# A change to a kernel

A Trainium2 kernel in raw Bass. Each change is traced through the code before it is run; then its result is given, and at the end why.

## The inputs

From the reference program:

~~~python
D_MODEL = 2048
BATCH = 1
SEQ = 256
DEPTH = 1
RMS_EPS = 1e-6
ATTN_HEADS = 16
ATTN_HEAD_DIM = 128
Q_LORA = 512
KV_LORA = 256
IDX_HEADS = 16
IDX_DIM = 64
INDEX_TOPK = 256
Q_BLOCK = 128
SSM_EXPAND = 2
SSM_INNER = SSM_EXPAND * D_MODEL
SSM_HEAD_DIM = 64
SSM_HEADS = SSM_INNER // SSM_HEAD_DIM
SSM_GROUPS = 8
SSM_HEADS_PER_GROUP = SSM_HEADS // SSM_GROUPS
SSM_STATE = 128
SSM_CONV = 4
SSM_CONV_DIM = SSM_INNER + 2 * SSM_GROUPS * SSM_STATE
SSM_CHUNK = 256
PEER_HEADS = 8
PEER_NKEYS = 128
PEER_EXPERTS = PEER_NKEYS * PEER_NKEYS
PEER_KEY_DIM = 128
PEER_TOPK = 16
PEER_BLOCK = 128
IN_WIDTHS = (Q_LORA, KV_LORA, IDX_DIM, IDX_HEADS, SSM_INNER, SSM_CONV_DIM, SSM_HEADS, D_MODEL, D_MODEL)
IN_WIDTH = sum(IN_WIDTHS)
IN_OFFSETS = tuple(int(o) for o in np.cumsum(IN_WIDTHS)[:-1])
kernel_name = "hybrid_dsa_mamba2_peer_block"
_drawn_inputs = setup_inputs
def setup_inputs(seed: int = 0) -> dict:
    key = jax.random.key(seed)
    ks = jax.random.split(key, 26)
    L = DEPTH
    f32 = jnp.float32
    def nrm(k, shape, fan_in):
        return jax.random.normal(k, shape, f32) * (fan_in ** -0.5)
    def gain(k, n):
        return 1.0 + 0.02 * jax.random.normal(k, (L, n), f32)
    dt0 = jnp.exp(jax.random.uniform(ks[13], (L, SSM_HEADS), f32, minval=float(np.log(1e-3)), maxval=float(np.log(1e-1))))
    return {
        "x": jax.random.normal(ks[0], (BATCH, SEQ, D_MODEL), f32),
        "g_norm1": gain(ks[1], D_MODEL),
        "w_in": nrm(ks[2], (L, D_MODEL, IN_WIDTH), D_MODEL),
        "g_cq": gain(ks[3], Q_LORA),
        "g_ckv": gain(ks[4], KV_LORA),
        "w_uq": nrm(ks[5], (L, Q_LORA, ATTN_HEADS * ATTN_HEAD_DIM), Q_LORA),
        "w_ukv": nrm(ks[6], (L, KV_LORA, ATTN_HEADS * 2 * ATTN_HEAD_DIM), KV_LORA),
        "g_qn": gain(ks[7], ATTN_HEAD_DIM),
        "g_kn": gain(ks[8], ATTN_HEAD_DIM),
        "w_iq": nrm(ks[9], (L, Q_LORA, IDX_HEADS * IDX_DIM), Q_LORA),
        "w_o_attn": nrm(ks[10], (L, ATTN_HEADS * ATTN_HEAD_DIM, D_MODEL), ATTN_HEADS * ATTN_HEAD_DIM),
        "conv_w": nrm(ks[11], (L, SSM_CONV, SSM_CONV_DIM), SSM_CONV),
        "conv_b": 0.02 * jax.random.normal(ks[12], (L, SSM_CONV_DIM), f32),
        "dt_bias": dt0 + jnp.log(-jnp.expm1(-dt0)),
        "a_log": jnp.log(jax.random.uniform(ks[14], (L, SSM_HEADS), f32, minval=1.0, maxval=16.0)),
        "d_skip": 1.0 + 0.1 * jax.random.normal(ks[15], (L, SSM_HEADS), f32),
        "g_ssm": gain(ks[16], SSM_INNER),
        "w_o_ssm": nrm(ks[17], (L, SSM_INNER, D_MODEL), SSM_INNER),
        "w_out": nrm(ks[18], (L, D_MODEL, D_MODEL), D_MODEL),
        "g_norm2": gain(ks[19], D_MODEL),
        "w_peer_q": nrm(ks[20], (L, D_MODEL, PEER_HEADS * 2 * PEER_KEY_DIM), D_MODEL),
        "peer_keys": nrm(ks[21], (L, PEER_HEADS, 2, PEER_NKEYS, PEER_KEY_DIM), PEER_KEY_DIM),
        "peer_u": nrm(ks[22], (L, PEER_EXPERTS, D_MODEL), D_MODEL),
        "peer_v": nrm(ks[23], (L, PEER_EXPERTS, D_MODEL), PEER_HEADS),
    }
def setup_inputs(seed=0):
    import zlib
    import numpy as np
    out = dict(_drawn_inputs(seed))
    spreads = {}
    factors = {'g_cq': 3.142,
     'g_ckv': 5.605,
     'g_qn': 6.281,
     'g_kn': 7.519,
     'g_ssm': 16.726,
     'conv_b': 3.958,
     'g_norm2': 7.468}
    for name, (base, spread) in spreads.items():
        noise = np.random.default_rng([zlib.crc32(name.encode()), seed]).standard_normal(out[name].shape)
        drawn = base * np.exp(spread * noise) if base else spread * noise
        out[name] = __import__('jax').numpy.asarray(drawn.astype(out[name].dtype))
    for name, factor in factors.items():
        out[name] = (out[name] * factor).astype(out[name].dtype)
    return out
~~~

## The kernel

This version passes the check below. Parts that the changes do not touch are left out, as marked.

~~~python
from contextlib import ExitStack
import concourse.bass as bass
from concourse import mybir
ALU = mybir.AluOpType
ACT = mybir.ActivationFunctionType
AX = mybir.AxisListType
# ... lines 7 to 12 stand in the diff
PIECE_KC = 2
RING = 4
AHEAD = RING - 1
# ... lines 16 to 21 stand in the diff
EPS = 1e-6
RSQRT_MAGIC = float(0x5F3759DF)
class Steps:
    def __init__(self, eng, sem):
        self.eng, self.sem, self.n, self.offset = eng, sem, 0, 0
    def mark(self, instruction):
        instruction.then_inc(self.sem, 1)
        self.n += 1
        return self.n
    def wait(self, n=None):
        self.eng.wait_ge(self.sem, self.offset + (self.n if n is None else n))
    def wait_apart(self, passed):
        self.wait()
        self.eng.sem_inc(passed, 1)
    def enter(self, index, per_trip, first=0):
        self.n -= first * per_trip
        self.start, self.per = self.n, per_trip
        self.offset, self.first = index * per_trip, first
# ... lines 40 to 42 left out
def hybrid_block(nc, x, g_norm1, w_in, g_cq, g_ckv, w_uq, w_ukv, g_qn, g_kn, w_iq, w_o_attn,
                 conv_w, conv_b, dt_bias, a_log, d_skip, g_ssm, w_o_ssm, w_out,
                 g_norm2, w_peer_q, peer_keys, peer_u, peer_v, out):
    T, D = x.shape[1], x.shape[2]
    NT = T // P
    KC = D // P
# ... lines 49 to 54 left out
    SH = dt_bias.shape[1]
    INNER = g_ssm.shape[1]
    SG = 8
    GH = SH // SG
    SHD = INNER // SH
# ... lines 60 to 63 left out
    PH = peer_keys.shape[1]
    NK = peer_keys.shape[3]
    PK = 16
# ... lines 67 to 76 left out
    KP = KC // PIECE_KC
# ... lines 78 to 88 left out
    G_P = 4 * KP
    n_wout = n_ssm + SG * G_P
    n_pq = n_wout + 4 * KP
    n_all = n_pq + 4 * KP
# ... lines 93 to 96 left out
    top = [(nc.sbuf_base + 63) // 64 * 64]
    most = [0]
    def sb(name, shape, dtype=F32):
        size = 4
        for s in shape[1:]:
            size *= s
        t = nc.alloc_sbuf_tensor_at(name, shape, dtype, offset=top[0])
        top[0] += (size + 31) // 32 * 32
        most[0] = max(most[0], top[0])
        return t
# ... lines 107 to 125 left out
    r_act = top[0]
    act_hi = sb("act_hi", [P, KC, T], F32R)
    act_lo = sb("act_lo", [P, KC, T], F32R)
    w_raw = sb("w_raw", [P, RING, PIECE_KC, BANK])
    w_hi = sb("w_hi", [P, RING, PIECE_KC, BANK], F32R)
    w_lo = sb("w_lo", [P, RING, PIECE_KC, BANK], F32R)
    conv_g = sb("conv_g", [P, TAPS + 1, 4])
    r_bc = top[0]
    bc_t = sb("bc_t", [P, 2 * SG, T])
    r_after_bc = top[0]
    attn_hi = sb("attn_hi", [P, HEADS, T], F32R)
    attn_lo = sb("attn_lo", [P, HEADS, T], F32R)
    r_after_attn = top[0]
# ... lines 139 to 160 left out
    top[0] = r_qi
# ... lines 162 to 164 left out
    top[0] = r_attn_end
# ... lines 166 to 168 left out
    top[0] = r_after_bc
    x_sb = sb("x_sb", [P, NT, D])
    x_junk = sb("x_junk", [P, D])
    rows = sb("rows", [P, 3, P])
    cqn = sb("cqn", [P, NT, QL])
    assert top[0] <= r_after_attn
    top[0] = r_attn_end
    ckvn = sb("ckvn", [P, NT, KVL])
    kidx2 = sb("kidx2", [P, NT, 2, IDXD])
    sp = sb("sp", [P, 8, NT * SH])
    x_junk2 = sb("x_junk2", [P, D])
    qi_lo = sb("qi_lo", [P, IDXH * IDXD // P, T], F32R)
    top[0] = r_after_bc
# ... lines 182 to 184 left out
    r_after_y = top[0]
# ... lines 186 to 202 left out
    UNITS = NT * PH
    top[0] = r_after_y
    x1 = sb("x1", [P, NT, D])
    r_keys = top[0]
    keys = sb("keys", [P, 2 * PH, P])
    top[0] = r_keys
    h2 = sb("h2", [P, NT, D])
    keys_t = sb("keys_t", [P, 2 * PH, NK])
    r_late = top[0]
    top[0] = r_bc
# ... lines 213 to 216 left out
    top[0] = r_after_bc
# ... lines 218 to 229 left out
    g_max = sb("g_max", [P, UNITS])
    g_sum = sb("g_sum", [P, UNITS])
    g_inv = sb("g_inv", [P, UNITS])
    eid = sb("eid", [P, UNITS, PK], U32)
    gate = sb("gate", [P, UNITS, PK])
    dots = sb("dots", [P, 2, PK])
# ... lines 236 to 243 stand in the diff
    top[0] = r_ident_end
    cand = sb("cand", [P, 2, PK, PK])
    pick = sb("pick", [P, 2, PK, PK])
    assert top[0] <= r_consts
    top[0] = r_act
    u_slots = sb("u_slots", [P, U_RING, D])
    r_v = top[0]
    v_slots = sb("v_slots", [P, V_RING, D])
    assert r_v == r_act + 2 * KC * T * 4 and 2 * D * 4 == RING * PIECE_KC * BANK * 4
    assert U_RING * D * 4 <= 2 * KC * T * 4
    assert top[0] <= r_after_bc and most[0] <= nc.sbuf_usable_end, most[0]
    with ExitStack() as ctx:
        def sem(name):
            return ctx.enter_context(nc.semaphore(name))
        acc = [ctx.enter_context(nc.psum_tensor(f"acc{i}", [P, 2, BANK], F32)) for i in "AB"]
        A, B = acc
        small = ctx.enter_context(nc.psum_tensor("small", [P, 2, BANK], F32))
        pair_d = ctx.enter_context(nc.psum_tensor("pair_d", [P, 2, BANK], F32))
        raw_landed = [sem(f"raw_landed{i}") for i in range(RING)]
        hi_split = sem("hi_split")
        lo_split = sem("lo_split")
        w_used = sem("w_used")
        acc_free_act = sem("acc_free_act")
        acc_free_dve = sem("acc_free_dve")
        small_full = sem("small_full")
        small_free_act = sem("small_free_act")
# ... lines 270 to 278 left out
        pool_passed = sem("pool_passed")
# ... lines 280 to 322 left out
        h2_ready = sem("h2_ready")
        unit_ids = sem("unit_ids")
        top_ready = sem("top_ready")
        gate_exp = sem("gate_exp")
        u_landed = [sem(f"u_landed{i}") for i in range(U_RING)]
        v_landed = [sem(f"v_landed{i}") for i in range(V_RING)]
        u_free = sem("u_free")
# ... lines 330 to 332 left out
        gelued = sem("gelued")
        weighed = sem("weighed")
        scaled = sem("scaled")
# ... lines 336 to 341 stand in the diff
        U_idx = U_first + 4
        U_cum = U_idx + IDXH
        U_attn = U_cum + 1
# ... lines 345 to 348 left out
        G_U, G_ACT, G_DVE = 4, 2, 2
        sf_act_g, sf_dve_g = sf_act_j + J * J_ACT, sf_dve_j + J * J_DVE
        U_late = U_ssm + SG * G_U
        sf_act_l, sf_dve_l = sf_act_g + SG * G_ACT, sf_dve_g + SG * G_DVE
# ... lines 353 to 358 left out
        af_dve_l, af_act_l = af_dve_g + 5 * SG, af_act_g + 2 * SG
# ... lines 360 to 368 left out
        def top_units(u):
            return range(2 * u, 2 * u + 2) if u < 8 else range(0)
# ... lines 371 to 377 left out
        def v_freed(r):
            return v_groups(r if r < V_IN_U else r + U_RING)
        def v_slot(n):
            if V_IN_U <= n < V_IN_U + U_RING:
                return u_slots[:, n - V_IN_U, :]
            return v_slots[:, v_ring(n) % V_RING, :]
        def v_landing(n):
# ... lines 385 to 390 stand in the diff
                    + sum(m % RING == k % RING and m <= k for m in gates))
        class At:
            def __init__(self, k, index=0, per=0):
# ... lines 394 to 396 left out
            def count(self, add=0):
# ... lines 398 to 411 left out
        def done(eng, at):
            eng.wait_ge(w_used, at.count(1))
        block = ctx.enter_context(nc.Block())
        @block.sync
        def _(sp):
            for t in range(NT):
                sp.dma_start(x_sb[:, t, :], x[0, t * P:(t + 1) * P, :]).then_inc(x_landed[t], 16)
            def piece(n, local, w, row0, col0, width=BANK):
                slot = local % RING
                if not (isinstance(n, int) and n < RING):
                    sp.wait_ge(lo_split, n - RING + 1)
                src = w[0, bass.ds(row0, PIECE_KC * P), bass.ds(col0, width)]
                sp.dma_start(w_raw[:, slot, :, 0:width],
                             src.rearrange("(k p) n -> p k n", p=P)).then_inc(raw_landed[slot], 16)
            def full_block(n, local, w, col0, width=BANK):
                for j in range(KP):
                    piece(n + j, local + j, w, j * PIECE_KC * P, col0, width)
            def gate_block(n, local, g):
                for j in range(KP):
                    slot = (local + j) % RING
# ... lines 432 to 439 left out
            for j in range(KP):
# ... lines 441 to 443 left out
                sp.dma_start(w_raw[:, n % RING, :, IN2 - SH:IN2],
                             src.rearrange("(k p) n -> p k n", p=P)).then_inc(raw_landed[n % RING], 16)
            for i, v in enumerate((dt_bias, a_log, d_skip)):
                sp.dma_start(steps_bc[:, i, :], v[0:1, :].broadcast_to([P, SH])).then_inc(steps_landed, 16)
# ... lines 448 to 462 left out
            for i, (b, k) in enumerate(YA_ORDER):
                piece(n_ya + i, i, w_o_attn, k * PIECE_KC * P, b * BANK)
            with sp.Fori(0, SG) as g:
                n = g * G_P + n_ssm
                full_block(n, 0, w_in, g * BANK + c_xbc)
                full_block(n + KP, KP, w_in, g * BANK + c_z)
                gate_block(n + 2 * KP, 2 * KP, g)
# ... lines 470 to 485 stand in the diff
            steps = Steps(pool, pool_step)
            def select(t, pattern, base, channel, fill):
                steps.wait()
                return pool.affine_select(out=t, in_=t, pattern=pattern, compare_op=ALU.is_ge, fill=fill,
                                          base=base, channel_multiplier=channel)
            steps.mark(pool.memset(ident[:, :], 0.0))
# ... lines 492 to 497 left out
            steps.wait()
            steps.mark(pool.affine_select(out=ident[:, :], in_=ident[:, :], compare_op=ALU.not_equal, fill=1.0,
                                          base=0, pattern=[[-1, P]], channel_multiplier=1))
# ... lines 501 to 508 left out
            steps.wait()
# ... lines 510 to 515 left out
            for n in range(n_bc0, n_bc0 + POOL_SPLITS):
                slot = n % RING
# ... lines 518 to 533 left out
            with pool.Fori(0, SG) as g:
# ... lines 535 to 542 left out
                pool.wait_ge(small_free_act, g * G_ACT + (sf_act_g + G_ACT))
# ... lines 544 to 552 left out
            for d in range(4):
                cols = slice(d * BANK, (d + 1) * BANK)
                pool.wait_ge(acc_free_dve, af_dve_l - 4 + d + 1)
                steps.mark(pool.tensor_tensor(yb[:, :, cols], yb[:, :, cols], gate_b[:, :, cols], ALU.mult))
                steps.wait()
                pool.tensor_tensor(ya[:, :, cols], ya[:, :, cols], yb[:, :, cols], ALU.add).then_inc(mixed, 1)
            pool.wait_ge(small_free_dve, sf_dve_l)
            pool.wait_ge(acc_free_dve, af_dve_l)
            for t in range(NT):
                pool.dma_start(x1[:, t, :], x[0, t * P:(t + 1) * P, :]).then_inc(late_landed[0], 16)
            pool.dma_start(keys[:, :, :], peer_keys[0].rearrange("h c k d -> k (h c) d")).then_inc(late_landed[1], 16)
            pool.dma_start(gain2[:, :], g_norm2[0:1, :].broadcast_to([P, D])).then_inc(late_landed[2], 16)
            def gather_u(u, k):
                n = PK * u + k
                if n >= U_RING:
# ... lines 568 to 575 stand in the diff
                    pool.wait_ge(lo_split, n_all - 2 * (1 - n))
                elif n < 6:
                    pool.wait_ge(w_used, n_all - 2 * (1 - n % 2))
                elif n < V_RING:
                    pool.wait_ge(h2_ready, NT)
                    pool.wait_ge(small_full, U_late + 20 + 4 * NT)
                if V_IN_U <= n < V_IN_U + U_RING:
                    pool.wait_ge(u_free, PK * UNITS - U_RING + n - V_IN_U + 1)
                    pool.sem_inc(pool_passed, 1)
                elif n >= V_RING:
# ... lines 586 to 594 stand in the diff
                gather_u(n // PK, n % PK)
            for n in range(PK):
                if n in FIRST_V_AT:
# ... lines 598 to 603 left out
            for n in range(len(FIRST_V_AT), PK * UNITS):
# ... lines 605 to 612 left out
                if V_IN_U - U_RING <= n < V_IN_U:
                    if n == V_IN_U - U_RING:
                        pool.wait_ge(v_ids, UNITS)
                    gather_v(n + U_RING)
        @block.scalar
        def _(act):
            def split(at):
                slot = at.k % RING
# ... lines 621 to 726 left out
            def trip(j, last=False):
# ... lines 728 to 737 left out
                for k in range(2):
                    tick(at(2 + k))
                    done(act, at(2 + k))
                    ps = (A if k == 0 else B)[:, :, :].rearrange("p t (h n) -> p t h n", h=2)
# ... lines 742 to 861 left out
            def spread_ids(u):
                act.wait_ge(unit_ids, u + 1)
                for g in range(4):
                    for i in range(4):
                        ins = act.activation(v_eid[i * GROUP:(i + 1) * GROUP, u, :, g],
                                             eid[g * GROUP:(g + 1) * GROUP, u, 4 * i:4 * i + 4], ACT.Copy)
                ins.then_inc(v_ids, 1)
            def query_scores(b):
                for t in range(NT):
                    full(U_late + 20 + NT * b + t)
                    act.activation(sc[t][:, 4 * b:4 * b + 4, :].rearrange("p c k -> p (c k)"),
                                   small[:, t, :], ACT.Copy, scale=rstd[:, t:t + 1]).then_inc(small_free_act, 1)
            for n in range(4 * KP):
# ... lines 875 to 886 left out
                if k == KP - 1:
                    done(act, At(n_pq + n))
                    act.activation(qp[:, b % 2].rearrange("p c t -> p (c t)"),
                                   (A if b % 2 == 0 else B)[:, :, :].rearrange("p b n -> p (b n)"),
                                   ACT.Copy).then_inc(acc_free_act, 1)
            query_scores(3)
            def spread_blocks():
                for g in range(4):
                    for i in range(4):
                        yield slice(i * GROUP, (i + 1) * GROUP), slice(g * GROUP, (g + 1) * GROUP), g, slice(4 * i, 4 * i + 4)
            def spread_gates(u):
                act.wait_ge(scaled, u + 1)
# ... lines 899 to 905 stand in the diff
                act.wait_ge(u_free, PK * (u + 1))
# ... lines 907 to 924 stand in the diff
            def split(at):
                slot = at.k % RING
                dve.wait_ge(hi_split, at.count(1))
                w = width_of(at)
                dve.tensor_tensor(w_lo[:, slot, :, 0:w], w_raw[:, slot, :, 0:w], w_hi[:, slot, :, 0:w].bitcast(F32),
# ... lines 930 to 933 left out
            def step(instruction):
                steps.mark(instruction)
                steps.wait()
# ... lines 937 to 1158 left out
            with dve.Fori(0, SG) as g:
# ... lines 1160 to 1217 left out
                for d in range(4):
# ... lines 1219 to 1221 left out
                    ps = (A, B, A, pair_d)[d]
# ... lines 1223 to 1231 left out
            for n in range(4 * KP):
# ... lines 1233 to 1238 left out
                if k == KP - 1:
# ... lines 1240 to 1242 left out
                    cols = slice(b * BANK, (b + 1) * BANK)
                    dve.tensor_tensor(x1[:, :, cols], x1[:, :, cols], (A, B)[b % 2][:, :, :],
                                      ALU.add).then_inc(acc_free_dve, 1)
            def top_experts(units, between):
                t, h, n = units[0] // PH, units[0] % PH, len(units)
                now = slice(units[0] % 8, units[0] % 8 + n)
                all_units = slice(units[0], units[0] + n)
                def wait():
                    steps.wait_apart(dve_passed)
# ... lines 1252 to 1280 left out
                wait()
                steps.mark(dve.tensor_copy(pair_f[:, 0:n, :, :], pair_hl[:, 0:n, :, :]))
                between()
                wait()
# ... lines 1285 to 1289 left out
                wait()
# ... lines 1291 to 1293 left out
                wait()
# ... lines 1295 to 1298 left out
                wait()
                dve.scalar_tensor_tensor(eid[:, all_units, :], part[:, 0, 0:n, :], float(NK), part[:, 1, 0:n, :],
                                         ALU.mult, ALU.add).then_inc(unit_ids, n)
            def some_dots(u, first, n):
                for k in range(first, first + n):
# ... lines 1304 to 1318 stand in the diff
                                  ALU.mult).then_inc(shared, 1)
                if u >= 2:
                    dve.wait_ge(v_free, 4 * (u - 1))
                dve.wait_ge(shared, u + 1)
                dve.tensor_tensor(weight[:, u % 2, :, :, :].rearrange("p q g i -> p (q g) i"),
                                  block_ident[:, :].unsqueeze(1).broadcast_to([P, PK, GROUP]),
                                  share_s[:, u % 2, :, :].rearrange("p q g -> p (q g)").unsqueeze(2)
# ... lines 1326 to 1339 stand in the diff
                    tick(At(n_pq + ticked[0]))
                    ticked[0] += 1
            ticked = [0]
            for n in range(FIRST_TOP + 1):
# ... lines 1344 to 1346 left out
                if n == 2:
# ... lines 1348 to 1350 left out
                    dve.sem_inc(rstd2_ready, 1)
                    dve.wait_ge(late_landed[2], 16)
                    dve.wait_ge(small_free_act, sf_act_l + 4)
                    dve.wait_ge(acc_free_dve, af_dve_l + 4)
                if 3 <= n < 3 + NT:
                    t = n - 3
                    dve.scalar_tensor_tensor(h2[:, t, :], x1[:, t, :], rstd[:, t:t + 1], gain2[:, :],
                                             ALU.mult, ALU.mult).then_inc(h2_ready, 1)
# ... lines 1359 to 1361 left out
            dve.wait_ge(h2_ready, NT)
# ... lines 1363 to 1384 left out
            for u in range(1, UNITS):
                some_dots(u, 0, 4)
                if u >= 2:
# ... lines 1388 to 1393 stand in the diff
                    some_dots(u, dotted[0], n)
                    dotted[0] += n
# ... lines 1396 to 1404 stand in the diff
            def piece(at, width, acc_out, hi, lo, kc, first, last, channels):
                slot = at.k % RING
                pe.wait_ge(lo_split, at.count(1))
                for i in range(PIECE_KC):
                    start, stop = first and i == 0, last and i == PIECE_KC - 1
                    if channels:
                        for c in range(4):
                            o = chan(acc_out, c)
                            wh = w_hi[:, slot, i, c * P:(c + 1) * P]
                            wl = w_lo[:, slot, i, c * P:(c + 1) * P]
                            ah, al = hi[:, kc + i, :], lo[:, kc + i, :]
                            pe.matmul(o, wh, ah, start=start and c % 2 == 0, stop=False, skip_group_check=True)
                            pe.matmul(o, wh, al, start=False, stop=False, skip_group_check=True)
                            ins = pe.matmul(o, wl, ah, start=False, stop=stop, skip_group_check=True)
                    else:
                        for t in range(NT):
                            o = acc_out[:, t, 0:width]
                            wh, wl = w_hi[:, slot, i, 0:width], w_lo[:, slot, i, 0:width]
                            ah, al = hi[:, kc + i, t * P:(t + 1) * P], lo[:, kc + i, t * P:(t + 1) * P]
                            pe.matmul(o, ah, wh, start=start, stop=False)
                            pe.matmul(o, ah, wl, start=False, stop=False)
                            ins = pe.matmul(o, al, wh, start=False, stop=stop)
                ins.then_inc(w_used, 1)
# ... lines 1428 to 1430 left out
            def transpose_to(out, in_, n=P):
                return pe.transpose(out, in_, ident[0:n, 0:n])
# ... lines 1433 to 1599 left out
            with pe.Fori(0, SG) as g:
# ... lines 1601 to 1625 left out
                for i in range(GH):
                    cols = slice(i * SHD, (i + 1) * SHD)
# ... lines 1628 to 1664 left out
            for n in range(4 * KP):
# ... lines 1666 to 1678 left out
                if b and k in X1_AT:
                    if n == KP + X1_AT[0]:
                        pe.wait_ge(small_free_act, sf_act_l + 4)
                    turn_x1(2 * (b - 1) + X1_AT.index(k))
            def key_scores(b):
                pe.wait_ge(acc_free_act, af_act_l + b + 1)
                for t in range(NT):
                    if b:
                        pe.wait_ge(small_free_act, sf_act_l + 4 + NT * (b - 1) + t + 1)
# ... lines 1688 to 1691 left out
            for n in range(4 * KP):
                b, k = n // KP, n % KP
                if n == 0:
                    pe.wait_ge(acc_free_dve, af_dve_l + 3)
# ... lines 1696 to 1698 left out
                if k == 0 and b:
                    pe.wait_ge(acc_free_dve, af_dve_l + 4)
                if k == 0 and b >= 2:
                    pe.wait_ge(acc_free_act, af_act_l + b - 1)
                piece(At(n_pq + n), BANK, (A, B)[b % 2], q_act_hi, q_act_lo, PIECE_KC * k, k == 0, k == KP - 1, True)
                if n < 2:
                    turn_x1(6 + n)
# ... lines 1706 to 1711 stand in the diff
                pe.wait_ge(weighed, u + 1)
                for q in range(4):
                    n = PK * u + 4 * q
                    together = 4 if n < V_PAIRS else 2
                    for first in range(0, 4, together):
                        group = range(first, first + together)
                        for g in group:
                            pe.wait_ge(*v_landing(n + g))
                        for c in range(4):
                            ps = ((A, B), (small, pair_d))[t][c // 2]
                            for g in group:
                                ins = pe.matmul(ps[g * GROUP:(g + 1) * GROUP, c % 2, :], weight[:, u % 2, q, g, :],
                                                v_slot(n + g)[:, c * BANK:(c + 1) * BANK],
                                                start=h == 0 and q == 0, stop=h == PH - 1 and q == 3)
                            if n + first == PK * UNITS - 2:
# ... lines 1727 to 1732 stand in the diff
_OUTS = [((1, 256, 2048), "float32")]
def kernel(**inputs):
    import numpy as _np
# ... lines 1736 to 1751 left out
~~~

## The check

Each version is built for the chip and then run in the instruction-level simulator with its race detector on. The run must end, and the outputs must be finite and agree with the reference within bounds. A version can fail by a data race, a semaphore race, a deadlock, NaN or inf, wrong values, a read of memory that it has not written, or a refusal by the build. The simulator fills memory that was never written with NaN and refuses most reads of bytes that still belong to an earlier tile. The race detector takes semaphore waits and drains, with what follows from them, as order. Queue order serves between TensorE's matmuls and transposes, except in the row-tile case below; on another engine it does not order a compute instruction's write after an earlier compute instruction's read, whatever the distance. It also counts as data races, when nothing orders them, two engines on one PSUM bank and 32-partition quadrant, reads included; two matmuls from different row tiles of one tiling mode into one bank and quadrant; and two Pool instructions in which different Q7 cores both read or both write the same 16 partitions, the cores being counted from each operand's start partition. A wait on an engine's compute instruction covers its earlier compute instructions. Most reads of SBUF or PSUM bytes last written under another tensor's name are refused, padding included.

## Change 1, to the kernel above

~~~diff
--- before.py
+++ after.py
@@ -7,6 +7,7 @@
 F32 = mybir.dt.float32
 F32R = mybir.dt.float32r
 I32 = mybir.dt.int32
+BF16 = mybir.dt.bfloat16
 U32 = mybir.dt.uint32
 P = 128
 BANK = 512
@@ -16,6 +17,11 @@
 U_RING = 4
 V_RING = 8
 GROUP = 32
+DENSE = 16
+TURN = 4
+HOT = 8
+HOT_RING = 6
+CHUNK = 32
 NEG = -1.0e30
 FAR = 3.0e38
 TAKEN = -3.4e38
@@ -236,8 +242,37 @@
     gelu_s = sb("gelu_s", [P, 2, PK // 4, 4])
     share_s = sb("share_s", [P, 2, PK // 4, 4])
     gm_s = sb("gm_s", [P, 2, PK // 4, 4])
+    gate_m = sb("gate_m", [P, UNITS, PK])
+    iota_k = sb("iota_k", [P, NK])
+    iota_ki = sb("iota_ki", [P, NK], I32)
     assert top[0] <= r_after_y
+    FIRST_DENSE = (NK - DENSE) * NK
+    PICKS = PH * PK
+    x1_dram = nc.dram_tensor("x1_dram", (T, D), F32, kind="Internal").ap()
+    assert DENSE * T <= NT * D and NT * PICKS == UNITS * PK
+    top[0] = r_after_y
+    dense_a = sb("dense_a", [P, DENSE, T])
+    top[0] = r_after_bc
+    h2_t = sb("h2_t", [P, KC, T])
+    r_dense = top[0]
+    dense_raw = sb("dense_raw", [P, 2, D])
+    top[0] = r_after_bc
+    x1_back = sb("x1_back", [P, NT, D])
+    top[0] = r_dense
+    hot = sb("hot", [P, HOT_RING, HOT, NK])
+    top[0] = r_keys + NT * D * 4
+    r_keys_t = top[0]
+    u_t = sb("u_t", [P, 2, TURN * P])
+    dot_junk = sb("dot_junk", [P, D], BF16)
+    top[0] = r_keys_t
+    hot_gate = sb("hot_gate", [P, 2, CHUNK, DENSE])
     top[0] = r_late
+    pick_hl = sb("pick_hl", [P, 2, UNITS * PK], U32)
+    pick_hlf = sb("pick_hlf", [P, 2, UNITS * PK])
+    pick_t = sb("pick_t", [P, 6, P])
+    assert top[0] <= r_late + 2 * PH * NK * 4
+    top[0] = r_late
+    assert r_dense + HOT_RING * HOT * NK * 4 <= r_after_bc + 2 * KC * T * 4 + 2 * PH * NK * 4
     sc = [sc_first, sb("sc_last", [P, 2 * PH, NK])]
     v_eid = sb("v_eid", [P, UNITS, PK // 4, 4], U32)
     weight = sb("weight", [P, 2, PK // 4, 4, GROUP])
@@ -336,6 +371,24 @@
         merged = sem("merged")
         summed = sem("summed")
         stored = sem("stored")
+        spilled = sem("spilled")
+        x1_landed = sem("x1_landed")
+        dense_landed = [sem(f"dense_landed{i}") for i in range(2)]
+        iota_ready = sem("iota_ready")
+        h2_turned = sem("h2_turned")
+        h2_copied = sem("h2_copied")
+        ut_full = sem("ut_full")
+        ut_copied = sem("ut_copied")
+        ut_used = sem("ut_used")
+        d_taken = sem("d_taken")
+        picks_ready = sem("picks_ready")
+        picks_turned = sem("picks_turned")
+        picks_back = sem("picks_back")
+        hot_gated = sem("hot_gated")
+        hot_ready = sem("hot_ready")
+        hot_used = sem("hot_used")
+        a_ready = sem("a_ready")
+        dense_used = sem("dense_used")
         U_turn_x = 1
         S0_dve = 1 + 8
         U_first = 9
@@ -385,6 +438,13 @@
             if V_IN_U <= n < V_IN_U + U_RING:
                 return u_landed[n - V_IN_U], (PK * UNITS // U_RING + 1) * 16
             return v_landed[v_ring(n) % V_RING], (v_ring(n) // V_RING + 1) * 16
+        U_TURNS = D // (TURN * P)
+        CHUNKS = T // CHUNK
+        HOTS = CHUNK // HOT
+        PICKS_AT, CHUNKS_AT, DENSE_V_AT = 33, 36, 44
+        MERGE_DOT, HOT_DOT, GATED_LAG = 151, 164, 11
+        def dense_u(period):
+            return period // 2 if period < 2 * DENSE and period % 2 else None
         def gate_loads(trips, k):
             gates = range(2 * KP, 3 * KP)
             return (trips * sum(m % RING == k % RING for m in gates)
@@ -470,16 +530,38 @@
                 for d in range(4):
                     for k in range(2):
                         piece(n + 3 * KP + 2 * d + k, 2 * d + k, w_o_ssm, g * BANK + k * PIECE_KC * P, d * BANK)
-            for base, w in ((n_wout, w_out), (n_pq, w_peer_q)):
-                with sp.Fori(0, 2) as d:
-                    for k in range(2):
-                        full_block(d * (2 * KP) + (base + k * KP), k * KP, w, d * (2 * BANK) + k * BANK)
-            sp.wait_ge(merged, 2)
-            sp.dma_start(out[0, 0:P, :], x1[:, 0, :]).then_inc(stored, 16)
+            with sp.Fori(0, 2) as d:
+                for k in range(2):
+                    full_block(d * (2 * KP) + (n_wout + k * KP), k * KP, w_out, d * (2 * BANK) + k * BANK)
+            for i in range(4 * KP):
+                piece(n_pq + i, i, w_peer_q, i % KP * PIECE_KC * P, i // KP * BANK)
+                if i == RING + 2:
+                    sp.wait_ge(acc_free_dve, af_dve_l + 4)
+                    for t in range(NT):
+                        sp.dma_start(x1_dram[t * P:(t + 1) * P, :], x1[:, t, :]).then_inc(spilled, 16)
+            def dense_block(table, i):
+                rows = slice(FIRST_DENSE + i * NK, FIRST_DENSE + (i + 1) * NK)
+                sp.dma_start(dense_raw[:, i % 2, :], table[0, rows, :]).then_inc(dense_landed[i % 2], 16)
+            sp.wait_ge(w_used, n_all)
+            for i in range(DENSE):
+                if i >= 2:
+                    sp.wait_ge(ut_full, U_TURNS * (i - 1))
+                dense_block(peer_u, i)
+            sp.wait_ge(ut_used, U_TURNS * DENSE)
+            sp.wait_ge(spilled, 16 * NT)
+            for t in range(NT):
+                sp.dma_start(x1_back[:, t, :], x1_dram[t * P:(t + 1) * P, :]).then_inc(x1_landed, 16)
+            sp.wait_ge(hot_used, CHUNKS * HOTS)
+            for i in range(DENSE):
+                if i >= 2:
+                    sp.wait_ge(dense_used, i - 1)
+                dense_block(peer_v, i)
+            sp.wait_ge(merged, 4)
+            sp.dma_start(out[0, 0:P, :], x1_back[:, 0, :]).then_inc(stored, 16)
             for c in range(4):
                 cols = slice(c * BANK, (c + 1) * BANK)
-                sp.wait_ge(merged, 2 + c + 1)
-                sp.dma_start(out[0, P:2 * P, cols], x1[:, 1, cols]).then_inc(stored, 16)
+                sp.wait_ge(merged, 4 + c + 1)
+                sp.dma_start(out[0, P:2 * P, cols], x1_back[:, 1, cols]).then_inc(stored, 16)
             sp.wait_ge(stored, 16 * 5)
         @block.gpsimd
         def _(pool):
@@ -568,8 +650,8 @@
                     pool.wait_ge(u_free, n - U_RING + 1)
                     pool.sem_inc(pool_passed, 1)
                 pool.indirect_dma_start(u_slots[:, n % U_RING, :], None, peer_u[0],
-                                        bass.IndirectOffsetOnAxis(ap=eid[:, u, k:k + 1], axis=0)
-                                        ).then_inc(u_landed[n % U_RING], 16)
+                                        bass.IndirectOffsetOnAxis(ap=eid[:, u, k:k + 1], axis=0),
+                                        bounds_check=FIRST_DENSE - 1, oob_is_err=False).then_inc(u_landed[n % U_RING], 16)
             def gather_v(n):
                 u, m = n // PK, n % PK
                 if n < 2:
@@ -586,9 +668,13 @@
                     pool.wait_ge(v_free, v_freed(v_ring(n) - V_RING))
                     pool.sem_inc(pool_passed, 1)
                 pool.indirect_dma_start(v_slot(n), None, peer_v[0],
-                                        bass.IndirectOffsetOnAxis(ap=v_eid[:, u, m // 4, m % 4:m % 4 + 1], axis=0)
-                                        ).then_inc(v_landing(n)[0], 16)
+                                        bass.IndirectOffsetOnAxis(ap=v_eid[:, u, m // 4, m % 4:m % 4 + 1], axis=0),
+                                        bounds_check=FIRST_DENSE - 1, oob_is_err=False).then_inc(v_landing(n)[0], 16)
             pool.wait_ge(w_used, n_pq)
+            steps.mark(pool.iota(iota_ki[:, :], pattern=[[1, NK]], base=0, channel_multiplier=0))
+            steps.wait()
+            pool.sem_inc(pool_passed, 1)
+            pool.tensor_copy(iota_k[:, :], iota_ki[:, :]).then_inc(iota_ready, 1)
             def next_u(n):
                 if n % PK == 0:
                     pool.wait_ge(unit_ids, n // PK + 1)
@@ -899,7 +985,7 @@
                 if u >= 2:
                     act.wait_ge(weighed, u - 1)
                 for lanes, tokens, g, picks in spread_blocks():
-                    act.activation(gm_s[lanes, u % 2, :, g], gate[tokens, u, picks], ACT.Copy)
+                    act.activation(gm_s[lanes, u % 2, :, g], gate_m[tokens, u, picks], ACT.Copy)
             def unit_gelu(u):
                 if u:
                     spread_gates(u)
@@ -907,18 +993,51 @@
                 for lanes, tokens, g, picks in spread_blocks():
                     ins = act.activation(gelu_s[lanes, u % 2, :, g], dots[tokens, u % 2, picks], ACT.Gelu)
                 ins.then_inc(gelued, 1)
-                if u == 0:
-                    spread_ids(1)
-                for v in top_units(u + 1):
+            def selected(u):
+                for v in top_units(u):
                     unit_softmax(v)
                     spread_ids(v)
+            def copy_h2(r):
+                act.wait_ge(h2_turned, r + 1)
+                act.activation(h2_t[:, 2 * r:2 * r + 2, :].rearrange("p c t -> p (c t)"), small[:, r % 2, :],
+                               ACT.Copy).then_inc(h2_copied, 1)
+            def dense_block(b):
+                for c in range(U_TURNS):
+                    n = U_TURNS * b + c
+                    act.wait_ge(ut_full, n + 1)
+                    if n >= 2:
+                        act.wait_ge(ut_used, n - 1)
+                    act.activation(u_t[:, n % 2, :], small[:, n % 2, :], ACT.Copy).then_inc(ut_copied, 1)
+                act.wait_ge(ut_used, U_TURNS * (b + 1))
+                act.activation(dense_a[:, b, :], pair_d[:, 0, b % 2 * T:(b % 2 + 1) * T], ACT.Gelu).then_inc(d_taken, 1)
+            def dense_blocks(period):
+                if dense_u(period) is not None:
+                    dense_block(dense_u(period))
+            def copy_picks():
+                act.wait_ge(picks_turned, 1)
+                act.activation(pick_t[:, 0:4, :].rearrange("p c t -> p (c t)"), A[:, 0, :], ACT.Copy).then_inc(picks_back, 1)
+                act.activation(pick_t[:, 4:6, :].rearrange("p c t -> p (c t)"), A[:, 1, 0:T], ACT.Copy).then_inc(picks_back, 1)
             for g in range(4):
                 lanes = slice(g * GROUP, (g + 1) * GROUP)
                 act.activation(block_ident[lanes, :], ident[lanes, lanes], ACT.Copy)
             spread_gates(0)
             unit_softmax(1)
+            unit_gelu(0)
+            spread_ids(1)
+            act.wait_ge(w_used, n_all)
+            for r in range(KC // 2):
+                copy_h2(r)
+            act.wait_ge(spilled, 16 * NT)
             for u in range(UNITS):
-                unit_gelu(u)
+                selected(u + 1)
+                for q in (0, 1):
+                    dense_blocks(4 * u + q)
+                if 4 * u + 1 == PICKS_AT:
+                    copy_picks()
+                if u + 1 < UNITS:
+                    unit_gelu(u + 1)
+                for q in (2, 3):
+                    dense_blocks(4 * u + q)
         @block.vector
         def _(dve):
             steps = Steps(dve, dve_step)
@@ -1304,15 +1423,22 @@
                     i = PK * u + k
                     dve.wait_ge(u_landed[i % U_RING], (i // U_RING + 1) * 16)
                     slot = u_slots[:, i % U_RING, :]
-                    dve.tensor_tensor_reduce(slot, slot, h2[:, u // PH, :], 1.0, 0.0, ALU.mult, ALU.add,
-                                             dots[:, u % 2, k:k + 1]).then_inc(u_free, 1)
+                    if i == PK:
+                        dve.wait_ge(small_free_act, sf_act_l + 4 + 4 * NT)
+                    if i >= PK:
+                        dve.wait_ge(u_free, i)
+                    dve.tensor_tensor_reduce(dot_junk[:, :] if i >= PK else slot, slot, h2[:, u // PH, :], 1.0, 0.0,
+                                             ALU.mult, ALU.add, dots[:, u % 2, k:k + 1]).then_inc(u_free, 1)
+                    after_dot(i)
             def scale_gates(units):
                 n = slice(units[0], units[-1] + 1)
                 dve.wait_ge(gate_exp, units[-1] + 1)
+                dve.wait_ge(unit_ids, units[-1] + 1)
                 step(dve.reciprocal(g_inv[:, n], g_sum[:, n]))
-                dve.tensor_tensor(gate[:, n, :], gate[:, n, :],
-                                  g_inv[:, n].unsqueeze(2).broadcast_to([P, len(units), PK]),
-                                  ALU.mult).then_inc(scaled, len(units))
+                step(dve.tensor_tensor(gate[:, n, :], gate[:, n, :],
+                                       g_inv[:, n].unsqueeze(2).broadcast_to([P, len(units), PK]), ALU.mult))
+                dve.scalar_tensor_tensor(gate_m[:, n, :], eid[:, n, :], float(FIRST_DENSE), gate[:, n, :],
+                                         ALU.is_lt, ALU.mult).then_inc(scaled, len(units))
             def weights_of(u):
                 dve.wait_ge(gelued, u + 1)
                 dve.tensor_tensor(share_s[:, u % 2, :, :], gelu_s[:, u % 2, :, :], gm_s[:, u % 2, :, :],
@@ -1326,14 +1452,68 @@
                                   .broadcast_to([P, PK, GROUP]), ALU.mult).then_inc(weighed, 1)
             def merge_first():
                 dve.wait_ge(v_free, 4 * PH)
+                dve.wait_ge(x1_landed, 16 * NT)
+                add_first()
+            def add_first():
                 for i, ps in enumerate((A, B)):
-                    cols = x1[:, 0, i * 2 * BANK:(i + 1) * 2 * BANK]
+                    cols = x1_back[:, 0, i * 2 * BANK:(i + 1) * 2 * BANK]
                     dve.tensor_tensor(cols, cols, ps[:, :, :].rearrange("p b n -> p (b n)"),
                                       ALU.add).then_inc(merged, 1)
+            def merge_dense():
+                dve.wait_ge(dense_used, DENSE)
+                dve.wait_ge(merged, 2)
+                add_first()
+            def picks_of():
+                ids = eid[:, :, :].rearrange("p u k -> p (u k)")
+                steps.mark(dve.tensor_scalar(pick_hl[:, 0, :], ids, 7, None, ALU.logical_shift_right))
+                step(dve.tensor_scalar(pick_hl[:, 1, :], ids, NK - 1, None, ALU.bitwise_and))
+                steps.mark(dve.tensor_scalar(pick_hlf[:, 0, :], pick_hl[:, 0, :], -float(NK - DENSE), None, ALU.add))
+                step(dve.tensor_copy(pick_hlf[:, 1, :], pick_hl[:, 1, :]))
+                dve.sem_inc(picks_ready, 1)
+            def gates_of(k):
+                now = slice(CHUNK * k % P, CHUNK * k % P + CHUNK)
+                t = CHUNK * k // P
+                hg = hot_gate[:, k % 2, :, :]
+                if k == 0:
+                    dve.wait_ge(ut_used, U_TURNS * DENSE)
+                    dve.wait_ge(picks_back, 2)
+                if k >= 2:
+                    dve.wait_ge(hot_used, HOTS * (k - 1))
+                step(dve.tensor_tensor(hg, pick_t[:, t, now].unsqueeze(2).broadcast_to([P, CHUNK, DENSE]),
+                                       iota_k[:, 0:DENSE].unsqueeze(1).broadcast_to([P, CHUNK, DENSE]), ALU.is_equal))
+                dve.tensor_tensor(hg, hg, pick_t[:, 4 + t, now].unsqueeze(2).broadcast_to([P, CHUNK, DENSE]),
+                                  ALU.mult).then_inc(hot_gated, 1)
+            def hot_of(j):
+                t, first = HOT * j // P, HOT * j % P
+                if j >= HOT_RING:
+                    dve.wait_ge(hot_used, j - HOT_RING + 1)
+                dve.tensor_tensor(hot[:, j % HOT_RING, :, :],
+                                  pick_t[:, 2 + t, first:first + HOT].unsqueeze(2).broadcast_to([P, HOT, NK]),
+                                  iota_k[:, :].unsqueeze(1).broadcast_to([P, HOT, NK]),
+                                  ALU.is_equal).then_inc(hot_ready, 1)
+            def weigh_dense(k):
+                dve.wait_ge(hot_used, HOTS * (k + 1))
+                a = dense_a[:, :, CHUNK * k:CHUNK * (k + 1)]
+                dve.tensor_tensor(a, a, (A, B)[k % 4 // 2][:, k % 2, 0:CHUNK * DENSE]
+                                  .rearrange("p (t b) -> p b t", b=DENSE), ALU.mult).then_inc(a_ready, 1)
+            def after_dot(i):
+                if i == MERGE_DOT:
+                    merge_first()
+                j = i - HOT_DOT
+                if 0 <= j < CHUNKS * HOTS:
+                    if j == 0:
+                        dve.wait_ge(iota_ready, 1)
+                    if j % HOTS == 0:
+                        gates_of(j // HOTS)
+                    hot_of(j)
+                if j >= GATED_LAG and (j - GATED_LAG) % HOTS == 0 and (j - GATED_LAG) // HOTS < CHUNKS:
+                    if j == GATED_LAG:
+                        dve.wait_ge(d_taken, DENSE)
+                    weigh_dense((j - GATED_LAG) // HOTS)
             def merge_last():
                 for c in range(4):
                     dve.wait_ge(summed, c + 1)
-                    cols = x1[:, 1, c * BANK:(c + 1) * BANK]
+                    cols = x1_back[:, 1, c * BANK:(c + 1) * BANK]
                     dve.tensor_tensor(cols, cols, (small, pair_d)[c // 2][:, c % 2, :], ALU.add).then_inc(merged, 1)
             def next_tick():
                 if ticked[0] < 4 * KP:
@@ -1388,6 +1568,8 @@
                     weights_of(u - 1)
                     if top_units(u - 1):
                         scale_gates(top_units(u - 1))
+                        if u == PH:
+                            picks_of()
                 dotted = [4]
                 def next_dots():
                     n = 1 if u == 1 else 2
@@ -1396,9 +1578,8 @@
                 if top_units(u):
                     top_experts(top_units(u), next_dots)
                 some_dots(u, dotted[0], PK - dotted[0])
-                if u == PH + 2:
-                    merge_first()
             weights_of(UNITS - 1)
+            merge_dense()
             merge_last()
         @block.tensor
         def _(pe):
@@ -1706,6 +1887,90 @@
                 if k == SCORES_AT and b:
                     key_scores(b - 1)
             key_scores(3)
+            def turn_h2(r):
+                if r >= 2:
+                    pe.wait_ge(h2_copied, r - 1)
+                for i in range(2):
+                    for t in range(NT):
+                        ins = transpose_to(small[:, r % 2, i * T + t * P:i * T + (t + 1) * P],
+                                           h2[:, t, (2 * r + i) * P:(2 * r + i + 1) * P])
+                ins.then_inc(h2_turned, 1)
+            def dense_dots(b):
+                def turn_u(c):
+                    n = U_TURNS * b + c
+                    if n >= 2:
+                        pe.wait_ge(ut_copied, n - 1)
+                    for i in range(TURN):
+                        first = (TURN * c + i) * P
+                        ins = transpose_to(small[:, n % 2, i * P:(i + 1) * P], dense_raw[:, b % 2, first:first + P])
+                    ins.then_inc(ut_full, 1)
+                pe.wait_ge(dense_landed[b % 2], (b // 2 + 1) * 16)
+                turn_u(0)
+                for c in range(U_TURNS):
+                    n = U_TURNS * b + c
+                    if c + 1 < U_TURNS:
+                        turn_u(c + 1)
+                    pe.wait_ge(ut_copied, n + 1)
+                    if c == 0 and b >= 2:
+                        pe.wait_ge(d_taken, b - 1)
+                    for i in range(TURN):
+                        kc = TURN * c + i
+                        ins = pe.matmul(pair_d[:, 0, b % 2 * T:(b % 2 + 1) * T], u_t[:, n % 2, i * P:(i + 1) * P],
+                                        h2_t[:, kc, :], start=kc == 0, stop=kc == KC - 1)
+                    ins.then_inc(ut_used, 1)
+            def turn_picks():
+                pe.wait_ge(picks_ready, 1)
+                pe.wait_ge(scaled, UNITS)
+                pe.wait_ge(merged, 2)
+                for c in range(2):
+                    for t in range(NT):
+                        at = (NT * c + t) * P
+                        transpose_to(A[:, 0, at:at + P], pick_hlf[:, c, t * PICKS:(t + 1) * PICKS])
+                for t in range(NT):
+                    ins = transpose_to(A[:, 1, t * P:(t + 1) * P],
+                                       gate[:, t * PH:(t + 1) * PH, :].rearrange("p u k -> p (u k)"))
+                ins.then_inc(picks_turned, 1)
+            def dense_gates(k):
+                if k == 0:
+                    pe.wait_ge(picks_back, 2)
+                if k >= 4:
+                    pe.wait_ge(a_ready, k - 3)
+                pe.wait_ge(hot_gated, k + 1)
+                o = (A, B)[k % 4 // 2][:, k % 2, :]
+                for j in range(HOTS * k, HOTS * (k + 1)):
+                    pe.wait_ge(hot_ready, j + 1)
+                    for i in range(HOT):
+                        n = (HOT * j + i) % CHUNK
+                        ins = pe.matmul(o[:, n * DENSE:(n + 1) * DENSE], hot[:, j % HOT_RING, i, :],
+                                        hot_gate[:, k % 2, n, :], start=True, stop=True)
+                    ins.then_inc(hot_used, 1)
+            def dense_sums(i):
+                if i == 0:
+                    pe.wait_ge(a_ready, CHUNKS)
+                pe.wait_ge(dense_landed[i % 2], (DENSE // 2 + i // 2 + 1) * 16)
+                for t in range(NT):
+                    for c in range(4):
+                        ps = ((A, B), (small, pair_d))[t][c // 2]
+                        ins = pe.matmul(ps[:, c % 2, :], dense_a[:, i, t * P:(t + 1) * P],
+                                        dense_raw[:, i % 2, c * BANK:(c + 1) * BANK],
+                                        start=t == 0 and i == 0, stop=t == 0 and i == DENSE - 1, skip_group_check=True)
+                ins.then_inc(dense_used, 1)
+            def beside(period):
+                if period == 0:
+                    pe.wait_ge(h2_ready, NT)
+                    for r in range(KC // 2):
+                        turn_h2(r)
+                    pe.wait_ge(h2_copied, KC // 2)
+                if dense_u(period) is not None:
+                    dense_dots(dense_u(period))
+                if period == 2 * DENSE - 1:
+                    pe.wait_ge(d_taken, DENSE)
+                if period == PICKS_AT:
+                    turn_picks()
+                if 0 <= period - CHUNKS_AT < CHUNKS:
+                    dense_gates(period - CHUNKS_AT)
+                if 0 <= period - DENSE_V_AT < DENSE:
+                    dense_sums(period - DENSE_V_AT)
             pe.wait_ge(small_free_act, sf_act_l + 4 + 4 * NT)
             for u in range(UNITS):
                 t, h = u // PH, u % PH
@@ -1727,6 +1992,7 @@
                                 ins.then_inc(summed, 1)
                         if n + first < PK * UNITS - 2:
                             ins.then_inc(v_free, 1)
+                    beside(4 * u + q)
 _INS = ["x", "g_norm1", "w_in", "g_cq", "g_ckv", "w_uq", "w_ukv", "g_qn", "g_kn", "w_iq", "w_o_attn",
         "conv_w", "conv_b", "dt_bias", "a_log", "d_skip", "g_ssm", "w_o_ssm", "w_out",
         "g_norm2", "w_peer_q", "peer_keys", "peer_u", "peer_v"]
~~~

### Trace

1. The hunks, in order.
- Constants: `BF16`, `DENSE`=16, `TURN`=4, `HOT`=8, `HOT_RING`=6, `CHUNK`=32.
- SBUF: new `gate_m`, `iota_k`, `iota_ki`. `dense_a` lies over `x1`; `h2_t` and `x1_back` start from `r_after_bc`, `dense_raw` and `hot` from `r_dense`; `u_t`, `dot_junk` and `hot_gate` lie over `keys_t`; the pick tiles lie over `sc_last`. `x1_dram` is new.
- Semaphores: eighteen names, `dense_landed` being a pair. Helpers: period constants and `dense_u`.
- SP: `w_peer_q` unrolled, x1 spill, dense loads, x1 return, stores from `x1_back`.
- Pool: gathers get `bounds_check=FIRST_DENSE - 1, oob_is_err=False`; an iota is added.
- ScalarE: gates from `gate_m`, h2 and u copies, dense Gelu, pick copies.
- VectorE: junk output, masked gates, picks, one-hots, dense weighting, merges moved.
- TensorE: h2/u/pick transposes and dense matmuls on `small`, `pair_d`, A, B.

2. Space. `h2_t` is 16·256·4 = 16384 B, as is `x1_back`; `dense_raw` is 16384 and `hot` is 6·8·128·4 = 24576. 16384+24576 = 40960 equals the asserted 32768+8192. Pick tiles take 2048+2048+3072 = 7168 of 8192. `u_t` and `dot_junk` take 4096 each over `keys_t`; `hot_gate`, 4096, covers only `u_t`. All fit.

3. Spill and return. SP waits `acc_free_dve, af_dve_l + 4`, so x1 is final. ScalarE waits `spilled, 16 * NT` before writing `dense_a` over x1, and TensorE waited `h2_ready` before the dense dots that ScalarE depends on. The return waits `ut_used` 4·16 = 64, after the last read of `h2_t`. `merge_first` waits `x1_landed` 32. This closes.

4. `pair_d` bank 0: blocks b−1 and b use two halves of one bank, and `d_taken, b - 1` covers only block b−2. Can block b's matmul meet the Gelu of b−1? Its first matmul waits `ut_copied, n + 1` with n=4b, and that ScalarE copy is queued after the Gelu of b−1. A wait on an engine's compute instruction covers its earlier compute instructions, so that line closes it. `small` banks alternate through `ut_copied, n - 1`; `u_t` through `ut_used, n - 1`.

5. `dense_landed[i % 2]`: load i waits `ut_full` 4(i−1), meaning block i−2 was awaited and turned. The first peer_v loads wait `hot_used` 32, after `hot` is dead. Waits of 16…128, then 144…256, each meet one DMA's increments.

6. Picks. The eids are ordered by `dve.wait_ge(unit_ids, units[-1] + 1)`. `id >> 7` minus 112 is 0..15 for dense experts and negative otherwise; `id & 127` is the row. The transposes place hi in A columns 0–255, lo in 256–511 and gates in A bank 1, matching `pick_t` 0:2, 2:4, 4:6. Each one-hot product writes [128 rows, 16 blocks] per token; 32 tokens fill 512 columns. `"p (t b) -> p b t"` matches `dense_a`. Values close.

7. Cycles. Period 33 is unit 8, q=1: TensorE waits `merged` 2, given at dot 151 (unit 9). `weights_of(8)` precedes it after dot 147, and `unit_gelu(8)` ran in ScalarE's iteration 7. `copy_picks` then precedes `unit_gelu(9)`. Dot 164 follows `weights_of(9)`, so period 36 can run. `hot_of(6)` at dot 170 needs `hot_used` 1, from period 36. `weigh_dense(4)` at dot 191 needs period 40, unit 10, weighed after dot 179. `weigh_dense(7)` at dot 203 needs period 43, still unit 10. Dense sums take periods 44–59. Pool's exact interleave is left out; the printed waits show no cycle.

8. PSUM accumulation. From unit 8 the gathered sums use `small` and `pair_d`; the period-31 wait `d_taken, DENSE` frees them. The dense t=1 matmuls have `start=False` into groups opened earlier, where the bits are set, so they add, as the Trainium skill's PSUM page states. For t=0, A and B restart after `a_ready` 8. `merge_dense` waits `dense_used` 16 and `merged` 2. This closes.

9. Dots. `dot_junk` is bf16, while the accumulator `dots` is fp32. Its rewrite is ordered by `dve.wait_ge(u_free, i)`, and its first use waits for the last key score. The iota is ordered by `steps.wait()` and `iota_ready`; `w_used, n_pq` precedes it.

10. Gathers. With `FIRST_DENSE` = 112·128 = 14336, an id above 14335 is dropped without an error. About 16 in 128 ids are of that kind, so among 128 tokens per gather the first gathers almost surely drop rows. Who wrote those rows of the slots? `u_slots` lies at `r_act`, over `act_hi` and `act_lo`. No printed memset fills it under its own name before unit 0. Dot 0 nevertheless takes the whole slot: `dve.tensor_tensor_reduce(dot_junk[:, :] if i >= PK else slot, slot, ...)`. In a dropped row the bytes were last written as activations. The zero in `gate_m` comes after this read and cannot prevent it.

11. Does finite stale data at least make the values right? For u, yes: finite dots times a zero gate give zero. For v, `v_slots` begins at `w_raw`; `w_raw`, `w_hi` and `w_lo` take 3·16384 = 49152 B, exactly six 8192-byte slots. Slot 6 therefore begins at `conv_g`. With the input's four taps, `conv_g` has (4+1)·4·4 = 80 B, rounded by `sb` to 96. The 16 padding bytes are columns 20–23 of slot 6, and no printed tile writes them before gather 6. A dropped row there leaves NaN fill, and `pe.matmul(..., weight, v_slot(n + g))` multiplies it by zero, which is still NaN, across its group of output rows. So the zero gate does not cover v either.

12. Could the dropped rows be written by other printed code? In-place dots write a u slot only after reading it, and nothing writes v slots except gathers. The remaining escape is a gather that fills or clamps dropped rows. The Trainium skill does not say how a dropped row is treated.

13. Weighing: space, banks, semaphore counts, dense arithmetic and printed waits close. The fault met first is the read in the earliest dots of `u_slots` rows whose gather was dropped, bytes belonging to `act_hi` or `act_lo`. It depends on data and not on schedule. The NaN padding in slot 6 comes later. The forecast is a refused stale read; doubt remains over how the simulator treats a dropped row.

Verdict before the run: it reads memory that it has not written, or goes out of bounds (chance of passing: 36 in 100).

### Result

The version produced NaN or inf.

~~~text
NonfiniteError: v_slots_172 has 40 nan elements, 0.06103515625%
~~~

## Trying a fix

Step 11 found this fault. 40 elements at 0.06103515625% make 65536, the 128 by 512 slice that one matmul reads. The 40 fit four padding columns, 20 to 23 of slot 6, in ten dropped rows. The `elif n < V_RING` branch is where each slot beyond `w_lo` can be filled first.

~~~diff
--- before.py
+++ after.py
@@ -662,4 +662,7 @@
                     pool.wait_ge(h2_ready, NT)
                     pool.wait_ge(small_full, U_late + 20 + 4 * NT)
+                    steps.mark(pool.memset(v_slots[:, n, :], 0.0))
+                    steps.wait()
+                    pool.sem_inc(pool_passed, 1)
                 if V_IN_U <= n < V_IN_U + U_RING:
                     pool.wait_ge(u_free, PK * UNITS - U_RING + n - V_IN_U + 1)
~~~

Slots 6 and 7 are zeroed after the waits that already protect their gathers, and `steps.wait()` orders each gather after its memset, so a dropped row holds zeros. Slots 0 to 5 lie exactly over split weights, which are finite. No wait on another engine is added, so no cycle. The risk is a second fault in the long dense part, which the run may not have reached, or an order that left-out lines decide. Chance of passing: 77 in 100.

The patched version passed the check.

The run confirms the cure in the simulator; the patched version was not run on a chip. The forecast's "Slots 0 to 5 lie exactly over split weights" is wrong for slots 0 and 1, which lie over the unsplit `w_raw`. "a dropped row holds zeros" is true only until slots 6 and 7 are reused. The patch writes more than the padding, and gathers 6 and 7 each wait for a memset.

## Why change 1 failed

Before the change the gathers had no bound, so every row of a `v_slots` slot was filled before its matmul read it. The rule that decides comes from the check, where unwritten memory is NaN and, as the message shows, NaN in the slice that a matmul reads ends the run, so a zero gate hides only finite bytes. On a chip those 16 bytes hold leftovers that may or may not be NaN, so harm is possible but unsettled.

The trace in hindsight. The forecast was wrong about the kind of failure, although step 11 reached the real cause, the padding columns of slot 6, and the pass of the patched version bears it out.

Step 13 is false: "The fault met first is the read in the earliest dots of `u_slots` rows". The run was stopped by NaN in `v_slots`; no read of `u_slots` was refused. The patched version still leaves skipped u rows unfilled and is not refused, so the check does not object to that read. The forecast of "a refused stale read" rested on a guess, as step 12 had left the treatment of a dropped row open.

The result settles that doubt for v: a skipped row is neither filled nor clamped. The pass of the patched version supports the closings of steps 2 to 9 in the simulator only.

To carry over. When a gather starts to skip rows and a zero weight is meant to hide them, check that every stale byte of the destination is finite, alignment padding of the tiles formerly there included.
